# A change to a kernel

A Trainium2 kernel in raw Bass. Each change is traced through the code before it is run; then its result is given, and at the end why.

## The inputs

From the reference program:

~~~python
D_MODEL = 2048
BATCH = 1
SEQ = 512
DEPTH = 1
HEAD_DIM = D_MODEL // 16
N_HEADS_MOBA = 6
N_HEADS_FOX = 6
N_HEADS_MEM = 4
W_MOBA = N_HEADS_MOBA * HEAD_DIM
W_FOX = N_HEADS_FOX * HEAD_DIM
W_MEM = N_HEADS_MEM * HEAD_DIM
MIX_WIDTH = W_MOBA + W_FOX + W_MEM
IN_WIDTH = 4 * W_MOBA + 4 * W_FOX + N_HEADS_FOX + 2 * W_MEM
N_MEM = 256
MOBA_BLOCK = 256
MOBA_TOPK = 3
MOBA_Q_CHUNK = 16
FOX_Q_BLOCK = 128
T5_BUCKETS = 32
T5_MAX_DIST = 128
EPS = 1e-6
NEG = -1e30
kernel_name = "hybrid_moba_fox_memory_parallel_heads"
_drawn_inputs = setup_inputs
def setup_inputs(seed: int = 0) -> dict:
    key = jax.random.key(seed)
    ks = jax.random.split(key, 11)
    f32 = jnp.float32
    x = jax.random.normal(ks[0], (BATCH, SEQ, D_MODEL), f32)
    mem = jax.random.normal(ks[1], (BATCH, N_MEM, D_MODEL), f32)
    w_in = jax.random.normal(ks[2], (DEPTH, D_MODEL, IN_WIDTH), f32) * D_MODEL ** -0.5
    b_forget = 2.0 + 0.5 * jax.random.normal(ks[3], (DEPTH, N_HEADS_FOX), f32)
    w_mem_kv = jax.random.normal(ks[4], (DEPTH, D_MODEL, 2 * W_MEM), f32) * D_MODEL ** -0.5
    w_out = jax.random.normal(ks[5], (DEPTH, MIX_WIDTH, D_MODEL), f32) * MIX_WIDTH ** -0.5
    g_pre = 1.0 + 0.1 * jax.random.normal(ks[6], (DEPTH, D_MODEL), f32)
    g_post = 1.0 + 0.1 * jax.random.normal(ks[7], (DEPTH, D_MODEL), f32)
    g_mem = 1.0 + 0.1 * jax.random.normal(ks[8], (DEPTH, D_MODEL), f32)
    rel_bias = 0.5 * jax.random.normal(ks[9], (N_HEADS_MOBA, T5_BUCKETS), f32)
    return {"x": x, "mem": mem, "w_in": w_in, "b_forget": b_forget, "w_mem_kv": w_mem_kv,
            "w_out": w_out, "g_pre": g_pre, "g_post": g_post, "g_mem": g_mem,
            "rel_bias": rel_bias}
def setup_inputs(seed=0):
    import zlib
    import numpy as np
    out = dict(_drawn_inputs(seed))
    spreads = {}
    factors = {'g_mem': 2.897}
    for name, (base, spread) in spreads.items():
        noise = np.random.default_rng([zlib.crc32(name.encode()), seed]).standard_normal(out[name].shape)
        drawn = base * np.exp(spread * noise) if base else spread * noise
        out[name] = jnp.asarray(drawn.astype(out[name].dtype))
    for name, factor in factors.items():
        out[name] = (out[name] * factor).astype(out[name].dtype)
    return out
~~~

## The kernel

This version passes the check below. Parts that the changes do not touch are left out, as marked.

~~~python
import math
from contextlib import ExitStack
import numpy as np
import concourse.bass as bass
from concourse import mybir
F32 = mybir.dt.float32
F32R = mybir.dt.float32r
BF16 = mybir.dt.bfloat16
ALU = mybir.AluOpType
ACTF = mybir.ActivationFunctionType
AX_X = mybir.AxisListType.X
P = 128
D = 2048
S = 512
KT = D // P
QB = S // P
NMEM = 256
MB = NMEM // P
DH = 128
NA, NB, NM = 6, 6, 4
NAB = NA + NB
NH = NAB + NM
WG = NA * DH
# ... lines 24 to 27 left out
BUCKETS, MAX_DIST = 32, 128
TABLE = 640
COL_F = 8 * WG
COL_QM = COL_F + NB
COL_GM = COL_QM + NM * DH
RING = 4
PIECE_KT = KT // 2
PW = PIECE_KT * P
STRIPS_MEM = 2 * NM
STRIPS = STRIPS_MEM + 2 * NM + 4 * NAB
PIECES = 2 * STRIPS
# ... lines 39 to 46 stand in the diff
    n = np.maximum(dist, 1).astype(np.float32)
    large = exact + (np.log(n / exact) / math.log(MAX_DIST / exact) * (BUCKETS - exact)).astype(np.int32)
    b = np.where(dist < exact, np.maximum(dist, 0), np.minimum(large, BUCKETS - 1))
    return ((b[None, :] == np.arange(BUCKETS)[:, None]) & (dist >= 0)[None, :]).astype(np.float32)
class MHead:
    def __init__(self, m):
        self.m, self.hh, self.scores, self.pt, self.y_tile = m, m, 2 * m, 2 * m, NAB + m
        self.memory, self.v = True, m
        self.strip_q = STRIPS_MEM + 2 * m
        self.strip_g = self.strip_q + 1
# ... lines 57 to 60 left out
        self.strip_q = STRIPS_MEM + 2 * NM + 4 * a
        self.strip_k, self.strip_v, self.strip_g = self.strip_q + 1, self.strip_q + 2, self.strip_q + 3
def build(nc, x, mem, w_in, b_forget, w_mem_kv, w_out, g_pre, g_post, g_mem, rel_bias, onehot, out):
    ctx = ExitStack()
    with ctx:
        base = [(nc.sbuf_base + 31) // 32 * 32]
        def place(name, shape, dt, at=None):
            off = base[0] if at is None else at
            t = nc.alloc_sbuf_tensor_at(name, shape, dt, offset=off)
            if at is None:
                base[0] = off + (4 * int(np.prod(shape[1:])) + 31) // 32 * 32
            return t, off
        xT, _ = place("xT", [P, 2, KT, S], F32R)
        y, y_at = place("y", [P, 2, NH, S], F32R)
        raw, _ = place("raw", [P, RING, PW], F32)
        ring, ring_at = place("ring", [P, RING, 2, PW], F32R)
        q, ws_at = place("q", [P, 2, S], F32R)
        prob, _ = place("prob", [P, 2, S], F32)
        kv, _ = place("kv", [P, 4 * S], F32R)
        pT, _ = place("pT", [P, 2, QB, S], F32R)
        bias, _ = place("bias", [P, S], F32)
        ybuf, ybuf_at = place("ybuf", [P, S], F32)
        gate, _ = place("gate", [P, S], F32)
        vT, _ = place("vT", [P, S], F32)
# ... lines 85 to 90 stand in the diff
        sq, _ = place("sq", [P, 8], F32)
        part, _ = place("part", [P, QB], F32)
        stat, _ = place("stat", [P, 6, 8], F32)
        negmax, _ = place("negmax", [P, QB], F32)
        rowmax, _ = place("rowmax", [P, QB], F32)
        rowsum, _ = place("rowsum", [P, QB], F32)
        rinv, _ = place("rinv", [P, QB], F32)
        pace, _ = place("pace", [P, QB], F32)
        stage, _ = place("stage", [P, 3, D], F32, at=ws_at)
        gain, _ = place("gain", [P, D], F32, at=ws_at + 3 * 4 * D)
        waste, _ = place("waste", [P, D], BF16, at=ybuf_at)
        hot, _ = place("hot", [BUCKETS, TABLE], F32, at=y_at + 4 * 8 * S)
        table, _ = place("table", [NA, TABLE], F32, at=y_at + 4 * 8 * S + 4 * TABLE)
        fbuf, _ = place("fbuf", [NB, 4, S], F32, at=y_at + 4 * 8 * S)
        o_sb, _ = place("o_sb", [P, QB, D], F32, at=ring_at)
        gpost, _ = place("gpost", [P, D], F32, at=ws_at)
        xres, _ = place("xres", [P, 2, D], F32, at=ws_at + 4 * D)
        waste_o, _ = place("waste_o", [P, QB, S], F32, at=ws_at + 3 * 4 * D)
        memT = y[:, 1, :, :].rearrange("p k (a t) -> p (k a) t", a=2).rearrange("p (h k) t -> p h k t", h=2)
        kmv = y[:, 0, 0:8, :].rearrange("p k (a t) -> p (k a) t", a=2)
        wout_split = xT[:, :, :, :].rearrange("p h k s -> p (h k s)").rearrange(
# ... lines 112 to 115 left out
        strip_ps = [pb("strip_ps0"), pb("strip_ps1")]
        score_ps = [pb("score_ps0"), pb("score_ps1")]
        pt_ps = [pb("pt_ps0"), pb("pt_ps1")]
# ... lines 119 to 124 stand in the diff
        def sem(name):
# ... lines 126 to 132 stand in the diff
        toep_stored = sem("toep_stored")
        negc_stored = sem("negc_stored")
        gpost_landed = sem("gpost_landed")
        xres_landed = [sem("xres_landed0"), sem("xres_landed1")]
        out_stored = sem("out_stored")
        pool_consts = sem("pool_consts")
        consts_ready = sem("consts_ready")
        hi_done = sem("hi_done")
        lo_done = sem("lo_done")
        piece_used = sem("piece_used")
# ... lines 143 to 145 left out
        root_done = sem("root_done")
        stat_step = sem("stat_step")
        tile_scaled = sem("tile_scaled")
# ... lines 149 to 154 stand in the diff
        wf_hi = sem("wf_hi")
        wf_ready = sem("wf_ready")
        f_done = sem("f_done")
        f_low = sem("f_low")
        f_z = sem("f_z")
        f_neg = sem("f_neg")
# ... lines 161 to 163 left out
        f_pool = sem("f_pool")
# ... lines 165 to 188 left out
        o_gained = sem("o_gained")
        ssq_done = sem("ssq_done")
        final_done = sem("final_done")
        block = ctx.enter_context(nc.Block())
        w_in_v = w_in[0].rearrange("(k p) n -> p k n", p=P)
        w_kv_v = w_mem_kv[0].rearrange("(k p) n -> p k n", p=P)
        w_out_v = w_out[0].rearrange("(e p) n -> p e n", p=P)
        def token_tile(t):
            return mem[0, P * t:P * (t + 1), :] if t < MB else x[0, P * (t - MB):P * (t - MB + 1), :]
        def out_e0(p):
# ... lines 199 to 211 stand in the diff
                for half in range(2):
# ... lines 213 to 232 stand in the diff
                for j in range(4):
                    if j == 3:
                        row = a * P if isinstance(a, int) else sp.snap(a * P)
                        if not isinstance(a, int) or a > 0:
                            sp.wait_ge(negmax_ready, head.scores)
# ... lines 238 to 241 left out
                        sp.dma_start(bias[:], src).then_inc(bias_landed, 16)
                    load_strip(head.strip_q + j, j % 2, w_in_v, col + WG * j)
            sp.wait_ge(toep_stored, 16)
            with sp.Fori(0, NA) as a:
                load_head(a, False)
            sp.wait_ge(f_scan, 1)
            sp.dma_start(negc_dram, fbuf[:, 1, :]).then_inc(negc_stored, 16)
            sp.wait_ge(negc_stored, 16)
# ... lines 250 to 256 left out
            sp.wait_ge(y_ready, NH)
            sp.dma_start(gpost[:], g_post.partition_broadcast(P)[:, 0, :]).then_inc(gpost_landed, 16)
            for s in range(2):
                sp.dma_start(xres[:, s], x[0, P * s:P * (s + 1), :]).then_inc(xres_landed[s], 16)
# ... lines 261 to 273 stand in the diff
                pe.matmul(dst, lhs[0], rhs[0], start=start, stop=False, skip_group_check=True)
                pe.matmul(dst, lhs[1], rhs[0], start=False, stop=False, skip_group_check=True)
                return pe.matmul(dst, lhs[0], rhs[1], start=False, stop=stop, skip_group_check=True)
            def strip(t, par, rhs, n):
# ... lines 278 to 284 stand in the diff
                        last = three(strip_ps[par][:, 0:n], (w[:, 0, k], w[:, 1, k]), (rhs[:, 0, kt], rhs[:, 1, kt]),
# ... lines 286 to 293 stand in the diff
                        kt = 4 * b + j
                        last = pe.transpose(tile_ps[b][:, P * j:P * (j + 1)], stage[:, t % 3, P * kt:P * (kt + 1)],
                                            ident[:])
                    last.then_inc(tile_turned, 1)
            def turn_v(head_v, strip_v, blocks):
                pe.wait_ge(strip_free, strip_v + 1)
                if not isinstance(head_v, int) or head_v > 0:
                    pe.wait_ge(v_ready, head_v)
                for b in range(blocks):
                    last = pe.transpose(vt_ps[:, P * b:P * (b + 1)], vT[:, P * b:P * (b + 1)], ident[:])
                last.then_inc(v_turned, 1)
            def scores(head, blocks):
                pe.wait_ge(strip_free, (head.strip_q if head.memory else head.strip_k) + 1)
                for qb in blocks:
                    qs = (q[:, 0, P * qb:P * (qb + 1)], q[:, 1, P * qb:P * (qb + 1)])
                    if head.memory:
                        dst = score_ps[qb // 2][:, NMEM * (qb % 2):NMEM * (qb % 2 + 1)]
# ... lines 311 to 313 left out
                    else:
                        n = P * (qb + 1)
                        dst = score_ps[qb % 2]
# ... lines 317 to 339 left out
            def prob_times_v(head):
# ... lines 341 to 347 left out
                for hl_v, hl_p in ((0, 0), (1, 0), (0, 1)):
                    for kb in range(nb):
# ... lines 350 to 352 left out
                        else:
                            v = kv[:, S * (2 + hl_v) + P * kb:S * (2 + hl_v) + P * (kb + 1)]
                        last = pe.matmul(o_ps[:, first:S], v, pT[:, hl_p, kb, first:S],
# ... lines 356 to 379 stand in the diff
                for h in range(2):
                    last = pe.matmul(o_ps[:], wf[:, 64 * kt:64 * kt + P], xT[:, h, kt], start=kt + h == 0,
                                     stop=kt == KT - 1 and h == 1, skip_group_check=True)
            last.then_inc(f_done, 1)
            turn_v(NM - 1, STRIPS_MEM - 1, MB)
# ... lines 385 to 393 left out
            def head_strips(a, last_head):
# ... lines 395 to 404 left out
                turn_v(head.v, head.strip_v, QB)
            head_strips(0, MHead(NM - 1))
            with pe.Fori(1, NAB) as a:
# ... lines 408 to 418 stand in the diff
                        last.then_inc(o_done, 1)
                return last
            last_head = ABHead(NAB - 1)
            pe.wait_ge(strip_free, STRIPS)
            pe.wait_ge(y_ready, NH - 1)
            for p in range(OPC):
                if p == OPC - 1:
                    pe.wait_ge(y_ready, NH)
# ... lines 427 to 433 stand in the diff
                    last = out_piece(c, p, (2, 3), score_ps)
                    if p < OPC - 1:
                        last.then_inc(out_used, 1)
            out_second_pair(0)
            with pe.Fori(1, OCH - 1) as c:
                pe.wait_ge(o_copied, QB * c - 2)
                for p in range(OPC):
                    out_piece(c, p, (0, 1), strip_ps)
                pe.wait_ge(o_copied, QB * c)
                out_second_pair(c)
            c = OCH - 1
            pe.wait_ge(o_copied, QB * c - 2)
            for p in range(OPC):
                out_piece(c, p, (0, 1), strip_ps)
            pe.wait_ge(o_copied, QB * c)
            for s in (2, 3):
                for p in range(OPC):
                    out_piece(c, p, (s,), (score_ps[s - 2],))
        def strip_piece(t, par, rnd, half):
# ... lines 453 to 459 stand in the diff
            first = NM + NM + 2 * head.a
            return (head.strip_q + j + 1, (j + 1) % 2, first + (j + 1) // 2)
        def turned(bank, g, memory):
            if memory:
                return [(slice(0, S), slice(0, MB), slice(2 * P * g, 2 * P * (g + 1)))]
# ... lines 465 to 473 left out
        LATER = [(0, 1), (1, 2)]
        @block.scalar
        def _(act):
            def hi(piece, *gates):
                n, slot, rnd, dst = piece
                act.wait_ge(raw_landed[slot], 16 * (rnd + 1))
                for s_, v_ in gates:
                    act.wait_ge(s_, v_)
                act.activation(dst[:, 0], raw[:, slot], ACTF.Copy).then_inc(hi_done, 1)
            def hi_strip(ref, half):
                t = ref[0]
                piece = strip_piece(*ref, half)
                if isinstance(t, int) and t < 2:
                    hi(piece)
                else:
# ... lines 489 to 495 stand in the diff
                    hi(out_split(c, p), (o_done, QB * c))
            def load_tile(t):
                act.dma_start(stage[:, t % 3], token_tile(t)).then_inc(stage_landed[t % 3], 16)
            def squares(t):
                act.wait_ge(stage_landed[t % 3], 16 * (t // 3 + 1))
                if t:
                    act.wait_ge(squares_done, t)
                act.activation(waste[:], stage[:, t % 3], ACTF.Square, accum_out=sq[:, t:t + 1]
                               ).then_inc(squares_done, 1)
            def root(count, col):
                act.wait_ge(root_asked, count)
                act.activation(stat[:, 1, col:col + 1], stat[:, 0, col:col + 1], ACTF.Sqrt).then_inc(root_done, 1)
            def hi_tile(t):
                for b in range(4):
                    act.wait_ge(tile_turned, 4 * t + b + 1)
                    act.activation(tile_dest(t, b, 0), four(tile_ps[b]), ACTF.Copy).then_inc(tile_hi, 1)
                if t + 3 < TILES:
                    load_tile(t + 3)
            def hi_y(head):
                act.wait_ge(y_raw, head.hh + 1)
                act.activation(y[:, 0, head.y_tile], ybuf[:], ACTF.Copy).then_inc(y_hi, 1)
            def tanh_gate(head):
                act.wait_ge(piece_used, 2 * head.strip_g + 2)
                if not isinstance(head.hh, int) or head.hh > 0:
                    act.wait_ge(y_raw, head.hh)
                act.activation(gate[:], strip_ps[1][:], ACTF.Tanh, scale=0.5).then_inc(gate_tanh, 1)
            def hi_q(head):
                act.wait_ge(piece_used, 2 * head.strip_q + 2)
                act.wait_ge(scores_done, head.scores)
                act.activation(q[:, 0], strip_ps[0][:], ACTF.Copy, scale=SCALE).then_inc(q_hi, 1)
            def hi_k(head):
                act.wait_ge(piece_used, 2 * head.strip_k + 2)
                act.activation(kv[:, 0:S], strip_ps[1][:], ACTF.Copy).then_inc(k_hi, 1)
            def hi_v(count, dst, n):
                act.wait_ge(v_turned, count + 1)
                act.activation(dst, vt_ps[:, 0:n], ACTF.Copy).then_inc(v_hi, 1)
            def exps(head, i):
                act.wait_ge(negmax_ready, head.scores + i + 1)
                if head.memory:
                    if head.m > 0:
                        act.wait_ge(pt_turned, head.pt - 1 + i)
                    for qb in (2 * i, 2 * i + 1):
                        cols = slice(NMEM * (qb % 2), NMEM * (qb % 2 + 1))
# ... lines 539 to 551 left out
            def while_q(last, split):
                tanh_gate(last)
                split(0)
                if last.memory:
                    exps(last, 0)
                    exps(last, 1)
                else:
                    exps(last, 2)
                    exps(last, 3)
                    hi_pt(last, 0)
                split(1)
            def while_k(head, last, split):
                if head is not None:
                    hi_q(head)
                split(0)
                if not last.memory:
                    hi_v(last.v, kv[:, 2 * S:3 * S], S)
                one, two = LATER[not last.memory]
                hi_pt(last, one)
                split(1)
                hi_pt(last, two)
            def while_v(head, last, split):
                if head is not None:
                    hi_k(head)
                split(0)
# ... lines 577 to 614 stand in the diff
                if m >= 2:
                    hi_y(MHead(m - 2))
                if m == 0:
                    act.wait_ge(f_done, 1)
                    act.activation(fbuf[:, 1], o_ps[32:32 + NB, :], ACTF.Copy).then_inc(f_low, 1)
# ... lines 620 to 629 left out
                else:
                    act.wait_ge(f_neg, 1)
                    act.activation(fbuf[:, 1], fbuf[:, 2], ACTF.Exp).then_inc(f_exp, 1)
                hi_strip(strip_after(head, 1), 1)
            def head_strips(a, last):
# ... lines 635 to 639 left out
                while_v(head, last, lambda half: hi_strip(strip_after(head, 2), half))
                final = isinstance(a, int) and a == NAB - 1
                if not final:
                    hi_strip(strip_after(head, 3), 0)
                exps(head, 0)
# ... lines 645 to 664 stand in the diff
                copy_out(c, 1)
                for p in range(OPC):
                    hi_out(c + 1, p)
# ... lines 668 to 673 left out
        def _(dve):
            steps = [0]
            def chain(ins):
                steps[0] += 1
                ins.then_inc(stat_step, 1)
                dve.wait_ge(stat_step, steps[0])
            def minus(dst, a_, hi_):
# ... lines 681 to 693 stand in the diff
                                               in1=stat[:, 0, c], op0=ALU.mult, op1=ALU.mult))
                chain(dve.tensor_scalar(stat[:, 3, c], stat[:, 3, c], -0.5, 1.5, ALU.mult, ALU.add))
                chain(dve.tensor_tensor(stat[:, 4, c], stat[:, 2, c], stat[:, 3, c], ALU.mult))
# ... lines 697 to 705 stand in the diff
                    minus(tile_dest(t, b, 1), four(tile_ps[b]), tile_dest(t, b, 0)).then_inc(tile_taken, 1)
            def gated(head):
                dve.wait_ge(pv_done, head.hh + 1)
                dve.wait_ge(strip_free, head.strip_g + 1)
                dve.scalar_tensor_tensor(out=ybuf[:], in0=o_ps[:], scalar=0.5, in1=gate[:], op0=ALU.mult,
                                         op1=ALU.mult).then_inc(y_raw, 1)
# ... lines 712 to 714 left out
            def silu_gate(head):
                dve.wait_ge(gate_tanh, head.hh + 1)
                dve.scalar_tensor_tensor(out=gate[:], in0=gate[:], scalar=1.0, in1=strip_ps[1][:], op0=ALU.add,
                                         op1=ALU.mult).then_inc(strip_free, 1)
            def lo_q(head):
                dve.wait_ge(q_hi, head.hh + 1)
                dve.scalar_tensor_tensor(out=q[:, 1], in0=strip_ps[0][:], scalar=SCALE, in1=q[:, 0].bitcast(F32),
                                         op0=ALU.mult, op1=ALU.subtract).then_inc(strip_free, 1)
            def lo_k(head):
                dve.wait_ge(k_hi, NM + head.a + 1)
                minus(kv[:, S:2 * S], strip_ps[1][:], kv[:, 0:S]).then_inc(strip_free, 1)
            def copy_v(strip_v, count, par, n):
                dve.wait_ge(piece_used, 2 * strip_v + 2)
                dve.tensor_copy(vT[:, 0:n], strip_ps[par][:, 0:n]).then_inc(strip_free, 1)
            def lo_v(count, lo_, hi_, n):
                dve.wait_ge(v_hi, count + 1)
                minus(lo_, vt_ps[:, 0:n], hi_).then_inc(v_ready, 1)
            def row_max(head, i, forgetting=False):
                dve.wait_ge(scores_done, head.scores + i + 1)
                if head.memory:
# ... lines 735 to 738 left out
                    dve.tensor_scalar(negmax[:, two], rowmax[:, two], -1.0, None, ALU.mult).then_inc(negmax_ready, 1)
# ... lines 740 to 749 left out
            def normalise(head, pair):
# ... lines 751 to 754 left out
                for qb in (2 * pair, 2 * pair + 1):
                    if head.memory:
                        part = prob[:, pair, NMEM * (qb % 2):NMEM * (qb % 2 + 1)]
                    else:
                        part = prob[:, qb % 2, 0:P * (qb + 1)]
# ... lines 760 to 770 left out
            def while_q(last, split, forgetting=False):
                if last.memory:
                    row_max(last, 0)
                    row_max(last, 1)
                else:
                    row_max(last, 2, forgetting)
                    row_max(last, 3, forgetting)
                silu_gate(last)
                split(0)
                if last.memory:
                    normalise(last, 0)
                    normalise(last, 1)
                else:
                    normalise(last, 1)
                    lo_pt(last, 0)
                split(1)
            def while_k(head, last, split):
                if head is not None:
                    lo_q(head)
                split(0)
                if not last.memory:
                    lo_v(last.v, kv[:, 3 * S:4 * S], kv[:, 2 * S:3 * S], S)
                one, two = LATER[not last.memory]
                lo_pt(last, one)
                split(1)
                lo_pt(last, two)
            def while_v(head, last, split):
                if head is not None:
                    lo_k(head)
                gated(last)
# ... lines 801 to 816 stand in the diff
            for t in range(STRIPS_MEM):
                if 1 <= t <= NM:
                    dve.wait_ge(k_hi, t)
                    minus(kmv[:, 4 * (t - 1) + 1], strip_ps[(t - 1) % 2][:, 0:NMEM], kmv[:, 4 * (t - 1)]
                          ).then_inc(strip_free, 1)
                if t > NM:
# ... lines 823 to 843 stand in the diff
            for m in range(NM):
                head = MHead(m)
                if m >= 2:
                    gated(MHead(m - 2))
                    lo_y(MHead(m - 2))
                if m == 0:
                    dve.wait_ge(f_low, 1)
                    dve.scalar_tensor_tensor(out=fbuf[:, 0], in0=o_ps[0:NB, :], scalar=bfor[:, 0:1], in1=fbuf[:, 1],
                                             op0=ALU.add, op1=ALU.add).then_inc(f_z, 1)
# ... lines 853 to 866 left out
            def head_strips(a, last, last_forgets, forgets):
# ... lines 868 to 879 left out
                if not final:
                    lo_strip(strip_after(head, 3), 0)
                normalise(head, 0)
                if not final:
                    lo_strip(strip_after(head, 3), 1)
            head_strips(0, MHead(NM - 1), False, False)
            dve.wait_ge(f_parts, 1)
            dve.tensor_tensor_scan(fbuf[:, 1], fbuf[:, 3], fbuf[:, 0], 0.0, ALU.add, ALU.add).then_inc(f_scan, 1)
            with dve.Fori(1, NA) as a:
                head_strips(a, ABHead(a - 1), False, False)
            head_strips(NA, ABHead(NA - 1), False, True)
            with dve.Fori(NA + 1, NAB - 1) as a:
# ... lines 892 to 925 stand in the diff
        @block.gpsimd
# ... lines 927 to 937 stand in the diff
                ins.then_inc(f_pool, 1)
                pool.wait_ge(f_pool, steps[0])
            z, e, s2, p = fbuf[:, 0], fbuf[:, 1], fbuf[:, 2], fbuf[:, 3]
            pool.wait_ge(f_z, 1)
            chain(pool.tensor_scalar(s2, z, 0.0, 2.0, ALU.min, ALU.mult))
            pool.tensor_tensor(s2, s2, z, ALU.subtract).then_inc(f_neg, 1)
            chain(pool.tensor_scalar(z, z, 0.0, None, ALU.min))
            pool.wait_ge(f_exp, 1)
            pool.tensor_scalar(p, e, 2.0, None, ALU.add).then_inc(f_den, 1)
# ... lines 947 to 955 left out
            pool.tensor_tensor(z, p, z, ALU.subtract).then_inc(f_parts, 1)
# ... lines 957 to 972 left out
~~~

## The check

Each version is built for the chip and then run in the instruction-level simulator with its race detector on. The run must end, and the outputs must be finite and agree with the reference within bounds. A version can fail by a data race, a semaphore race, a deadlock, NaN or inf, wrong values, a read of memory that it has not written, or a refusal by the build. The simulator fills memory that was never written with NaN and refuses most reads of bytes that still belong to an earlier tile.

## Change 1, to the kernel above

~~~diff
--- before.py
+++ after.py
@@ -39,8 +39,18 @@
 OCH = D // 512
 OPC = NH // 2
 TILES = MB + QB
+SCALE_DURING = {0: 2, 2: 3, 4: 4, 5: 5}
+TURN_AFTER = {1: 2, 3: 3, 5: 4, 6: 5}
+TAKE_DURING = {2: 2, 4: 3, 6: 4, 7: 5}
+POOL_PIECES = [0, 1, 2, 3, 5, 7, 9, 11, 13, 15]
 NEWTON = 3
 SERIES = [1.0 / (2 * k + 1) for k in range(8, 0, -1)]
+OUT_SLOT = [0, 1, 4, 5, 2, 3, 6, 7]
+def lo_count(n):
+    if isinstance(n, int) and n < 2 * STRIPS_MEM:
+        pool = n in POOL_PIECES
+        return pool, sum((i in POOL_PIECES) == pool for i in range(n + 1))
+    return False, n + 1 - len(POOL_PIECES)
 def bucket_onehot():
     dist = S - 1 - np.arange(TABLE)
     exact = BUCKETS // 2
@@ -85,6 +95,7 @@
         ident, _ = place("ident", [P, P], F32)
         ident_r, _ = place("ident_r", [P, P], F32R)
         mask_r, _ = place("mask_r", [P, P], F32R)
+        ones, _ = place("ones", [1, P], F32)
         relT, _ = place("relT", [BUCKETS, NA], F32)
         bfor, _ = place("bfor", [NB, 1], F32)
         wf_raw, _ = place("wf_raw", [P, KT, NB], F32)
@@ -119,6 +130,7 @@
         o_ps = pb("o_ps")
         vt_ps = pb("vt_ps")
         tile_ps = score_ps + pt_ps
+        gain_ps = strip_ps + [o_ps, vt_ps]
         table_dram = nc.dram_tensor("table_dram", [NA, TABLE], F32).ap()
         toep_dram = nc.dram_tensor("toep_dram", [NA * P, S], F32).ap()
         negc_dram = nc.dram_tensor("negc_dram", [NB, S], F32).ap()
@@ -126,7 +138,9 @@
             return ctx.enter_context(nc.semaphore(name))
         raw_landed = [sem(f"raw_landed{i}") for i in range(RING)]
         stage_landed = [sem(f"stage_landed{i}") for i in range(3)]
-        consts_landed = sem("consts_landed")
+        rel_landed = sem("rel_landed")
+        forget_landed = sem("forget_landed")
+        gain_row_landed = sem("gain_row_landed")
         gain_landed = sem("gain_landed")
         bias_landed = sem("bias_landed")
         table_stored = sem("table_stored")
@@ -149,6 +163,9 @@
         tile_turned = sem("tile_turned")
         tile_hi = sem("tile_hi")
         tile_taken = sem("tile_taken")
+        gain_made = sem("gain_made")
+        lo_pool = sem("lo_pool")
+        part_done = sem("part_done")
         table_made = sem("table_made")
         table_copied = sem("table_copied")
         wf_cleared = sem("wf_cleared")
@@ -199,13 +216,13 @@
             return (NAB + 2 * p) % NH
         @block.sync
         def _(sp):
-            sp.dma_start(relT[:], rel_bias.rearrange("h b -> b h"), allow_slow_non_contiguous=True).then_inc(consts_landed, 16)
-            sp.dma_start(hot[:], onehot).then_inc(consts_landed, 16)
+            sp.dma_start(gain[0:1, :], g_mem).then_inc(gain_row_landed, 16)
             def load(n, slot, view, rows, col, width):
                 col = col if isinstance(col, int) else sp.snap(col)
                 src = view[:, rows, bass.ds(col, width)]
                 if not isinstance(n, int) or n >= RING:
-                    sp.wait_ge(lo_done, n - RING + 1)
+                    by_pool, count = lo_count(n - RING)
+                    sp.wait_ge(lo_pool if by_pool else lo_done, count)
                 sp.dma_start(raw[:, slot].rearrange("p (k n) -> p k n", n=src.shape[-1]), src
                              ).then_inc(raw_landed[slot], 16)
             def load_strip(t, par, view, col):
@@ -213,20 +230,24 @@
                     load(2 * t + half, 2 * par + half, view, slice(PIECE_KT * half, PIECE_KT * (half + 1)), col, P)
             for t in range(STRIPS_MEM):
                 load_strip(t, t % 2, w_kv_v, P * t)
-                if t == 0:
-                    sp.dma_start(bfor[:], b_forget.rearrange("a h -> h a"), allow_slow_non_contiguous=True).then_inc(consts_landed, 16)
-                    sp.dma_start(wf_raw[:], w_in_v[:, :, COL_F:COL_F + NB]).then_inc(consts_landed, 16)
-                if t == 2:
+                if t == 1:
+                    sp.dma_start(relT[:], rel_bias.rearrange("h b -> b h"),
+                                 allow_slow_non_contiguous=True).then_inc(rel_landed, 16)
+                    sp.dma_start(hot[:], onehot).then_inc(rel_landed, 16)
+                    sp.dma_start(bfor[:], b_forget.rearrange("a h -> h a"),
+                                 allow_slow_non_contiguous=True).then_inc(forget_landed, 16)
+                    sp.dma_start(wf_raw[:], w_in_v[:, :, COL_F:COL_F + NB]).then_inc(forget_landed, 16)
+            for m in range(NM):
+                load_strip(MHead(m).strip_q, 0, w_in_v, COL_QM + P * m)
+                load_strip(MHead(m).strip_g, 1, w_in_v, COL_GM + P * m)
+                if m == 1:
                     sp.wait_ge(table_copied, 2)
                     sp.dma_start(table_dram, table[:]).then_inc(table_stored, 16)
-                if t == 5:
+                if m == 2:
                     sp.wait_ge(table_stored, 16)
                     sp.dma_start(toep_dram.rearrange("(h p) s -> h p s", h=NA),
                                  bass.AP(table_dram.tensor, P - 1, [[TABLE, NA], [-1, P], [1, S]])
                                  ).then_inc(toep_stored, 16)
-            for m in range(NM):
-                load_strip(MHead(m).strip_q, 0, w_in_v, COL_QM + P * m)
-                load_strip(MHead(m).strip_g, 1, w_in_v, COL_GM + P * m)
             def load_head(a, forgetting):
                 head = ABHead(a)
                 col = P * a if not forgetting else 4 * WG - NA * P + P * a
@@ -261,13 +282,13 @@
             for c in range(1, OCH):
                 load_out(c)
             for s in range(QB):
-                for half in range(2):
-                    sp.wait_ge(final_done, 2 * s + half + 1)
-                    sp.dma_start(out[0, P * s:P * (s + 1), 1024 * half:1024 * (half + 1)],
-                                 o_sb[:, s, 1024 * half:1024 * (half + 1)]).then_inc(out_stored, 16)
+                for j in range(4):
+                    sp.wait_ge(final_done, 4 * s + j + 1)
+                    sp.dma_start(out[0, P * s:P * (s + 1), S * j:S * (j + 1)],
+                                 o_sb[:, s, S * j:S * (j + 1)]).then_inc(out_stored, 16)
                 if s + 2 < QB:
                     sp.dma_start(xres[:, s % 2], x[0, P * (s + 2):P * (s + 3), :]).then_inc(xres_landed[s % 2], 16)
-            sp.wait_ge(out_stored, 16 * 2 * QB)
+            sp.wait_ge(out_stored, 16 * 4 * QB)
         @block.tensor
         def _(pe):
             def three(dst, lhs, rhs, start, stop):
@@ -278,7 +299,8 @@
                 if not isinstance(t, int) or t >= 2:
                     pe.wait_ge(strip_free, t - 1)
                 for half in range(2):
-                    pe.wait_ge(lo_done, 2 * t + half + 1)
+                    by_pool, count = lo_count(2 * t + half)
+                    pe.wait_ge(lo_pool if by_pool else lo_done, count)
                     w = ring[:, 2 * par + half].rearrange("p h (k m) -> p h k m", m=P)
                     for k in range(PIECE_KT):
                         kt = PIECE_KT * half + k
@@ -286,8 +308,8 @@
                                      kt == 0, kt == KT - 1)
                     last.then_inc(piece_used, 1)
             def turn_tile(t):
-                pe.wait_ge(tile_scaled, t + 1)
                 for b in range(4):
+                    pe.wait_ge(tile_scaled, 4 * t + b + 1)
                     if t > 0:
                         pe.wait_ge(tile_taken, 4 * (t - 1) + b + 1)
                     for j in range(4):
@@ -356,24 +378,33 @@
                                          start=(hl_v, hl_p, kb) == (0, 0, 0), stop=(hl_p == 1 and kb == nb - 1),
                                          skip_group_check=True)
                 last.then_inc(pv_done, 1)
-            pe.wait_ge(consts_landed, 64)
-            pe.matmul(vt_ps[0:NA, 0:S], relT[:], hot[:, 0:S], start=True, stop=True).then_inc(table_made, 1)
-            pe.wait_ge(table_copied, 1)
-            pe.matmul(vt_ps[0:NA, 0:TABLE - S], relT[:], hot[:, S:TABLE], start=True, stop=True
-                      ).then_inc(table_made, 1)
-            pe.wait_ge(consts_ready, 1)
+            def make_table(part):
+                if part == 0:
+                    pe.wait_ge(rel_landed, 32)
+                    cols = slice(0, S)
+                else:
+                    pe.wait_ge(table_copied, 1)
+                    cols = slice(S, TABLE)
+                pe.matmul(vt_ps[0:NA, 0:cols.stop - cols.start], relT[:], hot[:, cols], start=True, stop=True
+                          ).then_inc(table_made, 1)
+            pe.wait_ge(pool_consts, 3)
+            pe.wait_ge(gain_row_landed, 16)
+            for j in range(4):
+                pe.matmul(gain_ps[j][:], ones[:], gain[0:1, S * j:S * (j + 1)], start=True, stop=True
+                          ).then_inc(gain_made, 1)
             turn_tile(0)
             turn_tile(1)
             pe.wait_ge(tile_taken, 4 * MB)
             for t in range(STRIPS_MEM):
                 strip(t, t % 2, memT, NMEM)
+                if t in (2, 3):
+                    make_table(t - 2)
                 if t == STRIPS_MEM // 2 + 1:
                     pe.wait_ge(table_copied, 2)
                 if t > STRIPS_MEM // 2:
-                    m = t - 1 - STRIPS_MEM // 2
-                    turn_v(m, t - 1, MB)
-                if t % 2:
-                    turn_tile(MB + t // 2)
+                    turn_v(t - 1 - STRIPS_MEM // 2, t - 1, MB)
+                if t in TURN_AFTER:
+                    turn_tile(TURN_AFTER[t])
             pe.wait_ge(tile_taken, 4 * TILES)
             pe.wait_ge(wf_ready, 1)
             for kt in range(KT):
@@ -408,11 +439,11 @@
                 head_strips(a, ABHead(a - 1))
             def out_piece(c, p, blocks, banks):
                 e0 = out_e0(p)
-                pe.wait_ge(lo_done, PIECES + OPC * c + p + 1)
+                pe.wait_ge(lo_done, lo_count(PIECES + OPC * c + p)[1])
                 for s, bank in zip(blocks, banks):
                     for j in range(2):
                         tok = slice(P * s, P * (s + 1))
-                        w = wout_split[:, p, :, 512 * j:512 * (j + 1)]
+                        w = wout_split[:, OUT_SLOT[p], :, S * j:S * (j + 1)]
                         last = three(bank[:], (y[:, 0, e0 + j, tok], y[:, 1, e0 + j, tok]), (w[:, 0], w[:, 1]),
                                      p == 0 and j == 0, p == OPC - 1 and j == 1)
                     if p == OPC - 1:
@@ -427,7 +458,7 @@
                 out_piece(0, p, (0, 1), strip_ps)
                 if p == 1:
                     turn_probs(last_head, (1, 2))
-                if p == 3:
+                if p == 4:
                     prob_times_v(last_head)
             def out_second_pair(c):
                 for p in range(OPC):
@@ -453,7 +484,7 @@
             slot = 2 * par + half
             return 2 * t + half, slot, rnd, ring[:, slot]
         def out_split(c, p):
-            return PIECES + OPC * c + p, p % RING, PIECES // RING + 2 * c + p // RING, wout_split[:, p]
+            return PIECES + OPC * c + p, p % RING, PIECES // RING + 2 * c + p // RING, wout_split[:, OUT_SLOT[p]]
         def strip_after(head, j):
             if head.memory:
                 return (head.strip_g, 1, NM + head.m) if j == 0 else (head.strip_g + 1, 0, NM + head.m + 1)
@@ -489,7 +520,7 @@
                     hi(piece, (piece_used, 2 * t + half - RING + 1))
             def hi_out(c, p):
                 if isinstance(c, int) and c == 0:
-                    hi(out_split(0, p), (piece_used, PIECES))
+                    hi(out_split(0, p), (piece_used, PIECES - 1 if p < OPC // 2 else PIECES))
                 elif p < OPC - 1:
                     hi(out_split(c, p), (out_used, (OPC - 1) * (c - 1) + p + 1))
                 else:
@@ -577,38 +608,37 @@
                 hi_y(last)
                 split(1)
             load_tile(0)
-            act.dma_start(gain[:], g_mem.partition_broadcast(P)[:, 0, :]).then_inc(gain_landed, 16)
             load_tile(1)
             load_tile(2)
             squares(0)
             hi_strip((0, 0, 0), 0)
             root(1, 0)
+            squares(1)
             hi_strip((0, 0, 0), 1)
-            squares(1)
             root(2, 1)
+            act.wait_ge(gain_made, 4)
+            act.dma_start(gain[:], g_pre.partition_broadcast(P)[:, 0, :]).then_inc(gain_landed, 16)
             hi_tile(0)
             hi_tile(1)
-            act.wait_ge(tile_scaled, MB)
-            act.dma_start(gain[:], g_pre.partition_broadcast(P)[:, 0, :]).then_inc(gain_landed, 16)
             for t in range(STRIPS_MEM):
                 if 1 <= t <= NM:
                     act.wait_ge(piece_used, 2 * t)
                     act.activation(kmv[:, 4 * (t - 1)], strip_ps[(t - 1) % 2][:, 0:NMEM], ACTF.Copy
                                    ).then_inc(k_hi, 1)
+                if t in TAKE_DURING:
+                    hi_tile(TAKE_DURING[t])
                 for half in range(2):
                     hi_strip((t + 1, (t + 1) % 2, (t + 1) // 2), half)
-                if t % 2 == 0:
-                    if t:
-                        hi_tile(MB + t // 2 - 1)
-                    squares(MB + t // 2)
-                    root(MB + t // 2 + 1, MB + t // 2)
+                if t in SCALE_DURING:
+                    squares(SCALE_DURING[t])
+                    root(SCALE_DURING[t] + 1, SCALE_DURING[t])
                 if t >= 6:
                     hi_v(t - 6, kmv[:, 4 * (t - 6) + 2], NMEM)
                 if t == 7:
+                    act.wait_ge(forget_landed, 32)
                     act.wait_ge(wf_cleared, 1)
                     act.activation(wf[:, 0:KT * 64].rearrange("p (k c) -> p k c", c=64)[:, :, 0:NB], wf_raw[:],
                                    ACTF.Copy).then_inc(wf_hi, 1)
-            hi_tile(TILES - 1)
             hi_v(2, kmv[:, 4 * 2 + 2], NMEM)
             for m in range(NM):
                 head = MHead(m)
@@ -645,20 +675,22 @@
                 exps(head, 1)
                 if not final:
                     hi_strip(strip_after(head, 3), 1)
+                else:
+                    hi_out(0, 0)
+                    hi_out(0, 1)
             head_strips(0, MHead(NM - 1))
             with act.Fori(1, NAB - 1) as a:
                 head_strips(a, ABHead(a - 1))
             head_strips(NAB - 1, ABHead(NAB - 2))
             last_head = ABHead(NAB - 1)
-            while_q(last_head, lambda half: hi_out(0, half))
-            while_k(None, last_head, lambda half: hi_out(0, 2 + half))
-            while_v(None, last_head, lambda half: hi_out(0, 4 + half))
-            hi_out(0, 6)
-            hi_out(0, 7)
+            while_q(last_head, lambda half: hi_out(0, 2 + half))
+            while_k(None, last_head, lambda half: hi_out(0, 4 + half))
+            while_v(None, last_head, lambda half: hi_out(0, 6 + half))
             def copy_out(c, s):
                 act.wait_ge(o_done, QB * c + s + 1)
                 bank = (strip_ps + score_ps)[s]
-                act.activation(waste_o[:, s], bank[:], ACTF.Square, accum_out=part[:, s:s + 1])
+                act.activation(waste_o[:, s], bank[:], ACTF.Square, accum_out=part[:, s:s + 1]
+                               ).then_inc(part_done, 1)
                 act.activation(o_sb[:, s, bass.ds(c * S, S)], bank[:], ACTF.Copy).then_inc(o_copied, 1)
             with act.Fori(0, OCH - 1) as c:
                 copy_out(c, 0)
@@ -681,13 +713,16 @@
                 return dve.tensor_tensor(dst, a_, hi_.bitcast(F32), ALU.subtract)
             def lo(piece):
                 n, slot, rnd, dst = piece
+                if isinstance(n, int) and lo_count(n)[0]:
+                    return
                 dve.wait_ge(hi_done, n + 1)
                 minus(dst[:, 1], raw[:, slot], dst[:, 0]).then_inc(lo_done, 1)
             def lo_strip(ref, half):
                 lo(strip_piece(*ref, half))
-            def rstd(count, col):
+            def rstd(count, col, meanwhile=lambda: None):
                 c = slice(col, col + 1)
                 dve.tensor_scalar(stat[:, 0, c], sq[:, c], 1.0 / D, EPS, ALU.mult, ALU.add).then_inc(root_asked, 1)
+                meanwhile()
                 dve.wait_ge(root_done, count)
                 chain(dve.reciprocal(stat[:, 2, c], stat[:, 1, c]))
                 chain(dve.scalar_tensor_tensor(out=stat[:, 3, c], in0=stat[:, 2, c], scalar=stat[:, 2, c],
@@ -697,9 +732,15 @@
             def scale_tile(t):
                 dve.wait_ge(squares_done, t + 1)
                 rstd(t + 1, t)
-                dve.wait_ge(gain_landed, 16 if t < MB else 32)
-                dve.scalar_tensor_tensor(out=stage[:, t % 3], in0=stage[:, t % 3], scalar=stat[:, 4, t:t + 1],
-                                         in1=gain[:], op0=ALU.mult, op1=ALU.mult).then_inc(tile_scaled, 1)
+                if t >= MB:
+                    dve.wait_ge(gain_landed, 16)
+                for j in range(4):
+                    if t == 0:
+                        dve.wait_ge(gain_made, j + 1)
+                    part_ = stage[:, t % 3, S * j:S * (j + 1)]
+                    dve.scalar_tensor_tensor(out=part_, in0=part_, scalar=stat[:, 4, t:t + 1],
+                                             in1=gain_ps[j][:] if t < MB else gain[:, S * j:S * (j + 1)],
+                                             op0=ALU.mult, op1=ALU.mult).then_inc(tile_scaled, 1)
             def lo_tile(t):
                 for b in range(4):
                     dve.wait_ge(tile_hi, 4 * t + b + 1)
@@ -801,16 +842,10 @@
                 split(0)
                 lo_y(last)
                 split(1)
-            dve.wait_ge(pool_consts, 2)
+            dve.wait_ge(pool_consts, 3)
             dve.tensor_copy(ident_r[:], ident[:])
             dve.tensor_copy(mask_r[:], vT[:, 0:P]).then_inc(consts_ready, 1)
-            dve.wait_ge(table_made, 1)
-            dve.tensor_copy(table[:, 0:S], vt_ps[0:NA, 0:S]).then_inc(table_copied, 1)
-            dve.wait_ge(table_made, 2)
-            dve.tensor_copy(table[:, S:TABLE], vt_ps[0:NA, 0:TABLE - S]).then_inc(table_copied, 1)
             scale_tile(0)
-            lo_strip((0, 0, 0), 0)
-            lo_strip((0, 0, 0), 1)
             scale_tile(1)
             lo_tile(0)
             lo_tile(1)
@@ -823,21 +858,23 @@
                     if t > NM + 1:
                         dve.wait_ge(v_turned, t - 1 - NM)
                     copy_v(t - 1, None, (t - 1) % 2, NMEM)
+                if t in TAKE_DURING:
+                    lo_tile(TAKE_DURING[t])
                 for half in range(2):
                     lo_strip((t + 1, (t + 1) % 2, (t + 1) // 2), half)
-                if t % 2 == 0:
-                    if t:
-                        lo_tile(MB + t // 2 - 1)
-                    scale_tile(MB + t // 2)
+                if t in SCALE_DURING:
+                    scale_tile(SCALE_DURING[t])
+                if t in (3, 4):
+                    cols = slice(0, S) if t == 3 else slice(S, TABLE)
+                    dve.wait_ge(table_made, t - 2)
+                    dve.tensor_copy(table[:, cols], vt_ps[0:NA, 0:cols.stop - cols.start]).then_inc(table_copied, 1)
                 if t >= 6:
                     lo_v(t - 6, kmv[:, 4 * (t - 6) + 3], kmv[:, 4 * (t - 6) + 2], NMEM)
                 if t == 7:
                     dve.memset(wf.bitcast(F32), 0.0).then_inc(wf_cleared, 1)
-                    dve.wait_ge(consts_landed, 64)
                     dve.wait_ge(wf_hi, 1)
                     wf_v = wf[:, 0:KT * 64].rearrange("p (k c) -> p k c", c=64)
                     minus(wf_v[:, :, 32:32 + NB], wf_raw[:], wf_v[:, :, 0:NB]).then_inc(wf_ready, 1)
-            lo_tile(TILES - 1)
             dve.wait_ge(v_turned, NM - 1)
             copy_v(STRIPS_MEM - 1, None, 1, NMEM)
             lo_v(2, kmv[:, 4 * 2 + 3], kmv[:, 4 * 2 + 2], NMEM)
@@ -892,34 +929,35 @@
                 head_strips(a, ABHead(a - 1), True, True)
             head_strips(NAB - 1, ABHead(NAB - 2), True, True)
             last_head = ABHead(NAB - 1)
-            while_q(last_head, lambda half: lo(out_split(0, half)), True)
-            while_k(None, last_head, lambda half: lo(out_split(0, 2 + half)))
-            while_v(None, last_head, lambda half: lo(out_split(0, 4 + half)))
-            lo(out_split(0, 6))
-            lo(out_split(0, 7))
+            while_q(last_head, lambda half: lo(out_split(0, 2 + half)), True)
+            while_k(None, last_head, lambda half: lo(out_split(0, 4 + half)))
+            while_v(None, last_head, lambda half: lo(out_split(0, 6 + half)))
+            def add_squares(c, s):
+                dve.wait_ge(part_done, QB * c + s + 1)
+                one = slice(s, s + 1)
+                return dve.tensor_tensor(sq[:, one], sq[:, one], part[:, one], ALU.add)
             def gain_out(c, s):
                 dve.wait_ge(o_copied, QB * c + s + 1)
                 o = o_sb[:, s, bass.ds(c * S, S)]
-                one = slice(s, s + 1)
-                dve.tensor_tensor(sq[:, one], sq[:, one], part[:, one], ALU.add).then_inc(ssq_done, 1)
                 dve.tensor_tensor(o, o, gpost[:, bass.ds(c * S, S)], ALU.mult).then_inc(o_gained, 1)
             chain(dve.memset(sq[:], 0.0))
             dve.wait_ge(gpost_landed, 16)
             with dve.Fori(0, OCH - 1) as c:
-                gain_out(c, 0)
-                gain_out(c, 1)
-                for p in range(OPC):
-                    lo(out_split(c + 1, p))
-                gain_out(c, 2)
-                gain_out(c, 3)
+                for s in range(QB):
+                    if s == 2:
+                        for p in range(OPC):
+                            lo(out_split(c + 1, p))
+                    add_squares(c, s).then_inc(ssq_done, 1)
+                    gain_out(c, s)
             for s in range(QB):
-                gain_out(OCH - 1, s)
-                dve.wait_ge(ssq_done, QB * (OCH - 1) + s + 1)
-                rstd(TILES + s + 1, s)
+                dve.wait_ge(ssq_done, QB * (OCH - 2) + s + 1)
+                chain(add_squares(OCH - 1, s))
+                rstd(TILES + s + 1, s, lambda: gain_out(OCH - 1, s))
                 dve.wait_ge(xres_landed[s % 2], 16 * (s // 2 + 1))
-                dve.wait_ge(o_gained, QB * (OCH - 1) + s + 1)
-                for half in range(2):
-                    cols = slice(D // 2 * half, D // 2 * (half + 1))
+                for j in range(4):
+                    if j == 3:
+                        dve.wait_ge(o_gained, QB * (OCH - 1) + s + 1)
+                    cols = slice(S * j, S * (j + 1))
                     dve.scalar_tensor_tensor(out=o_sb[:, s, cols], in0=o_sb[:, s, cols], scalar=stat[:, 4, s:s + 1],
                                              in1=xres[:, s % 2, cols], op0=ALU.mult, op1=ALU.add
                                              ).then_inc(final_done, 1)
@@ -927,11 +965,16 @@
         def _(pool):
             pool.memset(ident[:], 0.0).then_inc(f_pool, 1)
             pool.memset(vT[:, 0:P], 0.0).then_inc(f_pool, 1)
+            pool.memset(ones[:], 1.0).then_inc(pool_consts, 1)
             pool.wait_ge(f_pool, 2)
             pool.affine_select(out=ident[:], in_=ident[:], compare_op=ALU.not_equal, fill=1.0, base=0,
                                pattern=[[-1, P]], channel_multiplier=1).then_inc(pool_consts, 1)
             pool.affine_select(out=vT[:, 0:P], in_=vT[:, 0:P], compare_op=ALU.is_ge, fill=NEG, base=0,
                                pattern=[[-1, P]], channel_multiplier=1).then_inc(pool_consts, 1)
+            for n in POOL_PIECES:
+                _, slot, _, dst = strip_piece(n // 2, n // 2 % 2, n // 4, n % 2)
+                pool.wait_ge(hi_done, n + 1)
+                pool.tensor_tensor(dst[:, 1], raw[:, slot], dst[:, 0].bitcast(F32), ALU.subtract).then_inc(lo_pool, 1)
             steps = [2]
             def chain(ins):
                 steps[0] += 1
~~~

### Trace

1. Hunks in order.
- Constants: the schedule tables, `POOL_PIECES` (10 entries), `OUT_SLOT`, `lo_count`.
- `ones` [1,128] is added; `gain_ps` aliases both `strip_ps`, `o_ps` and `vt_ps`.
- `consts_landed` splits into `rel_landed` and `forget_landed`; `gain_row_landed`, `gain_made`, `lo_pool` and `part_done` are new.
- SP: a one-row `gain` load, later constant loads, `table_dram` store after head m=1, Toeplitz copy after m=2, quarter output stores.
- PE: waits through `lo_count`, quarter `tile_scaled`, `make_table`, gain broadcast, new turn schedule, `OUT_SLOT`, `prob_times_v` at p=4.
- ACT: reordered start and strip loop; `hi_out(0,0)` and `hi_out(0,1)` move into the final `head_strips`; the rest shift by two; `part_done`.
- DVE: Pool pieces skipped, quarter scaling, table copies at t=3,4, out pieces renumbered, output statistics split.
- Pool: `ones`, and ten low-half subtractions.

2. Do the low-half counts agree? Below 16 Pool takes 0,1,2,3,5,7,9,11,13,15 and DVE takes 4,6,8,10,12,14. Piece 4 is DVE count 1, piece 14 is count 6, and piece 16 gives 17-10=7. `strip_piece(n // 2, n // 2 % 2, n // 4, n % 2)` gives for n=5 slot 1, round 1, which matches the load. Pool waits `hi_done` n+1, and reads and writes SBUF only. These counts are right through the strips.

3. Gain broadcast: `ones` is [1,128], the row is [1,512], and each fp32 output fills one bank. PE waits `pool_consts` 3, which needs all three increments, and `gain_row_landed` 16. ACT reloads `gain` only after `gain_made` 4. DVE takes `gain_ps[j]` as its only PSUM tensor input, after `gain_made` j+1. Strip 0 reuses `strip_ps[0]` after `tile_taken` 8, which follows `scale_tile(1)`. Legal and ordered.

4. Strip loop by hand.
- t=0: ACT does strip 1 and `squares(2)`; DVE scales tile 2 after `gain_landed` 16.
- PE turns tile 2 after strip 1, with `tile_scaled` 9 to 12 and `tile_taken` 5 to 8. ACT and DVE take it at t=2.
- t=3: DVE needs `table_made` 1, from PE after strip 2. PE's second table matmul needs `table_copied` 1, whose DVE predecessors need only piece 8. ACT's gate for piece 8 is `piece_used` 5.
- t=5: PE needs `table_copied` 2. DVE's t=4 work needs `root_done` 5, after ACT takes tile 3, which PE has already turned.
- t=6 and 7: `hi_tile(4)` meets `tile_turned` 20 and `hi_tile(5)` meets 24. `v_ready` 1 and 2 precede the second and third `turn_v` outputs.
No cycle appears here.

5. The table store moved. Who else owns those bytes? Relative to `y_at + 4 * 8 * S`, `hot` covers 0 to 2559 and `table` covers 2560 to 5119 on partitions 0 to 5. `fbuf` starts at 0 on the same six partitions: `fbuf[:,1]` is 2048 to 4095 and `fbuf[:,2]` is 4096 to 6143. Both overlap `table`.

6. In the old order SP stored the table at t=2 and waited `table_stored` at t=5, before loading strips 6 and 7. `f_done` therefore followed the store. Now `sp.dma_start(table_dram, table[:])` comes after the loads of strips 8 to 11. Its last load is n=23, which waits `lo_count(19)`, so `lo_done` 10. `table_stored` is waited only at m=2, by SP.

7. Does anything hold the `fbuf` writers back? ACT at m=0 waits only `f_done` and then writes `fbuf[:,1]`. PE's `f_done` needs the memory strips, the tiles and `wf_ready`, never `table_stored`. The t loop ends with strip 8, so pieces 18 and 19 are produced after this ACT instruction. The store is thus issued behind that first write, so `table` columns 0 to 383 are already replaced with forget sums.

8. Step 7 shows damage but also an order for that one pair. Other writers follow. Pool waits `f_z` and writes `s2`, `fbuf[:,2]`. ACT waits `f_neg` and writes Exp into `fbuf[:,1]` immediately before `hi_strip(strip_after(head, 1), 1)`, which is piece 21 if the branch is m=0. Lines 620 to 629 are left out, so the positions of 18 to 20 are not visible. Since pieces are counted in order and 21 follows at once, the likely position of Exp is behind 19. SP's DMA depends on low piece 19 only. Neither the Pool write nor the Exp write waits for the DMA, and the DMA waits for neither. The Trainium skill's DMA page ("DMA: Bandwidth & Descriptors") makes the completion semaphore the ordering a kernel has, and no writer waits on it. That is an unordered read against writes of the same bytes.

9. Remaining places: out pieces. `OUT_SLOT` sends p=0..3 to slots 0,1,4,5, which are k tiles 0 to 7 of both halves of `xT`. The last strip's half 0 reads those, so `PIECES - 1` is the right gate.

10. Does DVE match ACT's shift by two? ACT adds `hi_out(0, 0)` and `hi_out(0, 1)` in the final branch. DVE's tail now handles 2 to 7. DVE's `head_strips` has no hunk; its printed end has only `if not final: lo_strip(...)` around `normalise(head, 0)`. Its omitted lines are unchanged, and the earlier version handled 0 and 1 in `while_q`. Pool adds none. So low pieces 0 and 1 of c=0 are never made.

11. Following that: before the output loop `lo_done` reaches PIECES-10+6. `out_piece(0, 6)` waits PIECES+7-10, one more. PE stops, so `o_done` never rises and ACT's `copy_out(0,0)` never increments `part_done`. DVE waits in `add_squares(0,0)` before its next eight low pieces. This cycle holds on every schedule, but only at the end of the run.

12. Output statistics: `ssq_done` totals 12, and the last waits are 9 to 12. `final_done` and `out_stored` use four quarters each. These counts fit.

13. Two faults stand. The output phase hangs for certain if reached. Long before it, during the memory heads, the table DMA reads bytes that Pool and ACT rewrite with no semaphore between them. The race detector should meet that pair first. The hidden ACT lines leave some doubt about the Exp position, with the hang as the alternative.

Verdict before the run: it fails with a data race (chance of passing: 2 in 100).

### Result

The version failed with a data race.

~~~text
RaceCondition: Single-core race (core 0)
READ(table_80) without proper synchronization with prior op WRITE(fbuf_81) which is Pool instruction #22, but this READ is only synchronized with Pool instructions through #20. The current op is SDMA packets on HWDGE queue of SP (qSPDynamicHW) engines 0,1,2,3,4,5 (#29 on engine 0).
Prior Instruction I-4641 :  PL TensorTensor wait:S[f_pool]>=3 out=[dt.float32@fbuf_81_set+1024:[[2048, 6], [1, 512]]] in=[dt.float32@fbuf_81_set+1024:[[2048, 6], [1, 512]], dt.float32@fbuf_81_set:[[2048, 6], [1, 512]]] op=AluOpType.subtract  update:S[f_neg]++1
Current Instruction I-139 :  SP DMACopy wait:S[table_copied]>=2 out=[dt.float32@table_dram_set:[[640, 6], [1, 640]]] in=[dt.float32@table_80_set:[[640, 6], [1, 640]]] queue=qSPDynamicHW mode=Copy oob_is_err=True cce_op=AluOpType.bypass single_packet=False ant_dge_precooked=True  update:S[table_stored]+=16
~~~

## Trying a fix

Step 8 found this race: READ(table_80) is SP's store, and Pool #22 is the `fbuf[:, 2]` subtract raising `f_neg`, beyond the synchronized #20. The store must finish before `f_done`. Step 10's missing low pieces 0 and 1 need DVE calls as well.

~~~diff
--- before.py
+++ after.py
@@ -238,15 +238,15 @@
                                  allow_slow_non_contiguous=True).then_inc(forget_landed, 16)
                     sp.dma_start(wf_raw[:], w_in_v[:, :, COL_F:COL_F + NB]).then_inc(forget_landed, 16)
-            for m in range(NM):
-                load_strip(MHead(m).strip_q, 0, w_in_v, COL_QM + P * m)
-                load_strip(MHead(m).strip_g, 1, w_in_v, COL_GM + P * m)
-                if m == 1:
+                if t == 5:
                     sp.wait_ge(table_copied, 2)
                     sp.dma_start(table_dram, table[:]).then_inc(table_stored, 16)
-                if m == 2:
+                if t == 6:
                     sp.wait_ge(table_stored, 16)
                     sp.dma_start(toep_dram.rearrange("(h p) s -> h p s", h=NA),
                                  bass.AP(table_dram.tensor, P - 1, [[TABLE, NA], [-1, P], [1, S]])
                                  ).then_inc(toep_stored, 16)
+            for m in range(NM):
+                load_strip(MHead(m).strip_q, 0, w_in_v, COL_QM + P * m)
+                load_strip(MHead(m).strip_g, 1, w_in_v, COL_GM + P * m)
             def load_head(a, forgetting):
                 head = ABHead(a)
@@ -930,4 +930,6 @@
             head_strips(NAB - 1, ABHead(NAB - 2), True, True)
             last_head = ABHead(NAB - 1)
+            lo(out_split(0, 0))
+            lo(out_split(0, 1))
             while_q(last_head, lambda half: lo(out_split(0, 2 + half)), True)
             while_k(None, last_head, lambda half: lo(out_split(0, 4 + half)))
~~~

Strip 7 is loaded only after `table_stored` 16, and PE needs strip 7 before `f_done`, so every `fbuf` write follows the store. `table_copied` 2 needs DVE's t=4 work, whose latest pieces, 10 and 11, SP has loaded by t=5. The two added low pieces bring `lo_done` to PIECES-10+8 before the output loop, in ACT's order. Left-out PE and SP lines around the last gate strip remain the chief risk of a second fault. Chance of passing: 83 in 100.

The patched version passed the check.

The pass shows that the reported race is gone and that the run ends; it was not run on a chip. The patch cures the fault, but gives up the store's late place: strip 6's loads now follow `table_copied` 2 and strip 7's follow `table_stored`. "The store must finish before `f_done`" is too strong: finishing before ACT's first `fbuf[:, 1]` write suffices. No run tested the two DVE calls alone, and their need rests on left-out lines.

## Why change 1 failed

Overlapping accesses by different engines, or by an engine and a DMA, one of them a write, need synchronization; that rule comes from the message and the overlap from the code. Before the change, SP waited for `table_stored` at t == 5, ahead of the loads of strips 6 and 7, hence ahead of `f_done` and the `fbuf` writes.

A chip is harmed too. ACT writes `fbuf[:, 1]` before it makes pieces 18 and 19, so the store reads `table` columns 0 to 383 already overwritten.

The trace in hindsight. The forecast was right, by the true cause. Steps 5 to 8 decided it.

Step 8, "depends on low piece 19 only": SP also waits `table_copied` 2. Step 4, "need only piece 8": the DVE work before that copy also needs, among others, `k_hi` 3. Neither changes the outcome.

Step 11 puts the hang too late. DVE's `while_v` calls `gated(last)`, which waits for the last `pv_done`, before its `split(0)`. By then DVE has made only low pieces 2 to 5, so `lo_done` is PIECES-10+4. PE raises that `pv_done` only after `out_piece(0, 4, ...)`, which waits for PIECES-10+5. If low pieces 0 and 1 are missing, PE and DVE stop there, before `out_piece(0, 6, ...)` and `add_squares(0, 0)`.

Step 8 guessed Exp's place from left-out lines; the message does not settle it. Step 10 leaned on DVE's left-out `head_strips` lines. The patched version adds `lo(out_split(0, 0))` and `lo(out_split(0, 1))` and passes, which agrees with step 10. The hang itself was not run.

To carry over. When a DMA read of an aliased buffer is moved later, list every writer that reuses the overlapping bytes after the data to be read, and check that each is ordered after that DMA's read, as by a wait for its completion semaphore, directly or through a chain. When pieces move between stages on one engine, check that the partner engine's stage list moved with them.
